# A change to a kernel

A Trainium2 kernel in Tile. Each change is traced through the code before it is run; then its result is given, and at the end why.

## The inputs

From the reference program:

~~~python
D_MODEL = 1024
BATCH = 1
SEQ = 512
DEPTH = 1
DEC_BATCH = 8
DEC_SEQ = 8
PAST_LEN = 4096
PAGE_SIZE = 128
D_MIX = D_MODEL
LRU_WIDTH = D_MIX // 2
LRU_HEADS = 8
LRU_HEAD_DIM = LRU_WIDTH // LRU_HEADS
LRU_C = 8.0
CONV_W = 4
POOL_WIDTH = D_MIX - LRU_WIDTH
POOL_WINDOWS = (2, 4, 8, 16)
POOL_GROUPS = len(POOL_WINDOWS)
POOL_GROUP_DIM = POOL_WIDTH // POOL_GROUPS
POOL_MAX = max(POOL_WINDOWS)
D_FF = 2816
MEM_LEN = 256
XA_HEADS = 4
XA_HEAD_DIM = D_MODEL // XA_HEADS
EPS = 1e-6
kernel_name = "hymba_rglru_pool_macaron_memxattn_step"
~~~

The reference program's inputs, by name, type and shape:

~~~text
x_prompt: float32 [1, 512, 1024]
x_sample: float32 [8, 8, 1024]
mem_prompt: float32 [1, 256, 1024]
state_conv: float32 [1, 8, 3, 512]
state_lru: float32 [1, 8, 512]
state_pool: float32 [1, 8, 15, 512]
cache_mem_k: float32 [1, 8, 256, 4, 256]
cache_mem_v: float32 [1, 8, 256, 4, 256]
ffn1_norm: float32 [1, 1024]
ffn1_w_gate: float32 [1, 1024, 2816]
ffn1_w_up: float32 [1, 1024, 2816]
ffn1_w_down: float32 [1, 2816, 1024]
mix_norm: float32 [1, 1024]
w_in: float32 [1, 1024, 1536]
conv_w: float32 [1, 4, 512]
conv_b: float32 [1, 512]
lru_wa: float32 [1, 8, 64, 64]
lru_ba: float32 [1, 512]
lru_wx: float32 [1, 8, 64, 64]
lru_bx: float32 [1, 512]
lru_lambda: float32 [1, 512]
pool_w: float32 [1, 4, 128, 128]
pool_scale: float32 [1, 512]
w_out: float32 [1, 1024, 1024]
xattn_norm: float32 [1, 1024]
mem_norm: float32 [1, 1024]
xattn_wq: float32 [1, 1024, 1024]
xattn_wk: float32 [1, 1024, 1024]
xattn_wv: float32 [1, 1024, 1024]
xattn_wo: float32 [1, 1024, 1024]
ffn2_norm: float32 [1, 1024]
ffn2_w_gate: float32 [1, 1024, 2816]
ffn2_w_up: float32 [1, 1024, 2816]
ffn2_w_down: float32 [1, 2816, 1024]
final_norm: float32 [1024]
~~~

## The kernel

This version passes the check below. Parts that the changes do not touch are left out, as marked.

~~~python
from collections import deque
from contextlib import ExitStack
import concourse.bass as bass
import concourse.tile as tile
from concourse import mybir
from concourse.masks import make_identity
from concourse._compat import with_exitstack
F32 = mybir.dt.float32
F32R = mybir.dt.float32r
AF = mybir.ActivationFunctionType
ALU = mybir.AluOpType
AX = mybir.AxisListType
PSUM = bass.MemoryType.PSUM
P = 128
DC = 8
TP, TS = 512, 64
T = TP + TS
HT = T // 2
# ... lines 19 to 23 left out
TAIL = ((0, 320), (320, T))
WARM = 6
WRB, WSB = 6, 4
KP = DC // 2
# ... lines 28 to 30 left out
NB, ST = 8, 8
# ... lines 32 to 34 left out
CN = CE - (CW - 1)
LB, PB = 12, 4
PW = 15
PS = TP + PW
PE_ = PS + NB * (ST + PW)
WINS = (2, 4, 8, 16)
ML = 256
XH, HD = 4, 256
EPS = 1e-6
NEG = {"g1": 0, "g2": 1, "gx": 0}
_C = {}
_n = 0
for _name, _w in (
    ("g1", 8), ("gm", 8), ("gx", 8), ("g2", 8), ("gf", 8), ("gk", 8),
    ("cw", 16), ("cb", 4), ("ba", 4), ("bx", 4), ("lam", 4), ("ps", 4), ("ic", 15),
):
    _C[_name] = _n
    _n += _w
NCONST = _n
NSTATE = LC * NB * 3 + LC * NB + LC * NB * PW
O_PC, O_SC = 0, 12
O_PL, O_SL = 108, 112
O_PP, O_SP = 144, 204
NSMALL = 684
@with_exitstack
def hybrid_step(ctx, tc, a):
    nc = tc.nc
    v, s, te = nc.vector, nc.scalar, nc.tensor
    const = ctx.enter_context(tc.tile_pool(name="const", bufs=1))
    wp = ctx.enter_context(tc.tile_pool(name="wp", bufs=WSB))
    rows = ctx.enter_context(tc.tile_pool(name="rows", bufs=2))
    now, ends = {}, {}
    def begin(name, **kw):
        cm = tc.tile_pool(name=name, reuse_waits="tile", **{"bufs": 1, **kw})
        now[name] = cm.__enter__()
        ends[name] = cm
        return now[name]
    def end(*names):
        for name in names:
            ends.pop(name).__exit__(None, None, None)
            now.pop(name)
    def f(ap):
# ... lines 77 to 84 stand in the diff
        c = _C[name] + i
        return cst[:, c:c + 1]
    x = const.tile([P, DC, T], F32, name="x")
    pair_ = const.tile([P, 2], F32, name="ones")
    ones, eps = pair_[:, 0:1], pair_[:, 1:2]
    v.memset(ones, 1.0 / (DC * P))
    v.memset(eps, EPS)
    ident = const.tile([P, P], F32, name="ident")
    make_identity(nc, ident)
    mean = const.tile([P, P], F32R, name="mean")
    v.tensor_scalar(mean, ident, 0.0, 1.0 / (DC * P), op0=ALU.mult, op1=ALU.add)
    neg = const.tile([P, 2, DC], F32, name="neg")
    def negate(*names):
        for name in names:
            v.tensor_scalar(neg[:, NEG[name], :], cst[:, _C[name]:_C[name] + DC], -1.0, None, op0=ALU.mult)
    negate("g1", "g2")
    def ncol(name, i=0):
        return neg[:, NEG[name], i:i + 1]
    s.activation(rows.tile([P, T], F32, tag="acc", bufs=1, name="table")[:, :1], ones, AF.Sqrt)
    begin("ff", space=PSUM)
    chain, latest, pinned = [None], [None], [False]
    def after_(i, j):
        tc.add_manual_dep(i.ins, j.ins.name, mybir.DependencyInfo(
            mybir.DependencyClass.NoSync, mybir.DependencyReason.DATA), reason="order")
    def mm(*args, **kw):
        i = te.matmul(*args, **kw)
        latest[0] = i.ins
        if "ff" in now or pinned[0]:
            if chain[0] is not None:
                tc.add_manual_dep(i.ins, chain[0].name, mybir.DependencyInfo(
                    mybir.DependencyClass.NoSync, mybir.DependencyReason.DATA), reason="order")
            chain[0] = i.ins
        return i
    warm = now["ff"].tile([P, 512], F32, tag="u", bufs=2, name="warm")
    for _ in range(WARM):
        mm(warm[:, :P], lhsT=ident, rhs=ident, start=True, stop=True)
    scratch = ctx.enter_context(tc.tile_pool(name="scratch", bufs=1, space=bass.MemoryType.DRAM))
    dsum = [scratch.tile([NQ, P, 2, 2 * P], F32, name=f"dsum{i}") for i in range(FAST)]
    jobs = deque()
    for i in range(FAST * NQ):
        w = a["f2_d"][i // NQ, i % NQ].rearrange("p b k n -> p b (k n)")
        jobs.append((dsum[i // NQ][i % NQ], w[:, 0:2, :], w[:, 3:4, :].to_broadcast([P, 2, 2 * P])))
    added = deque()
    def background(n=1):
        for _ in range(min(n, len(jobs) + len(added))):
# ... lines 130 to 141 left out
    def split(hi, lo, src, scale=None):
        if scale is None:
            i = cast[0] = s.copy(hi, src)
            if first[0] is not None:
                after_(i, first[0])
            return v.tensor_tensor(out=lo, in0=src, in1=f(hi), op=ALU.subtract)
        s.activation(hi, src, AF.Copy, scale=scale)
        return v.scalar_tensor_tensor(out=lo, in0=src, scalar=scale, in1=f(hi), op0=ALU.mult, op1=ALU.subtract)
    def panel(dram, n, m, name, behind=None, load_behind=None):
        raw = wp.tile([P, n, m], F32, tag="wr", bufs=WRB, name=f"wr_{name}")
# ... lines 152 to 154 left out
        hi = wp.tile([P, n, m], F32R, tag="wh", name=f"wh_{name}")
        lo = wp.tile([P, n, m], F32R, tag="wl", name=f"wl_{name}")
        i = split(hi, lo, raw)
# ... lines 158 to 160 left out
    def mm3(out, w, xx, first, last):
        (wh, wl), (xh, xl) = w, xx
        steps = ((wh, xh), (wh, xl), (wl, xh))
        for i, (lhs, rhs) in enumerate(steps):
            for o, r in zip(out, rhs):
                mm(o, lhsT=lhs, rhs=r, start=first and i == 0, stop=last and i == 2)
    def outs(ps, n=HT):
        return [ps[:, h, :n] for h in range(2)]
    def project(ps, w, xx, order=range(DC), hs=(0, 1), first=True, last=True):
        order = list(order)
        for i, k in enumerate(order):
            mm3([ps[:, h, :HT] for h in hs], (w[0][:, k, :], w[1][:, k, :]),
                [[t[:, k, h * HT:(h + 1) * HT] for h in hs] for t in xx],
                first and i == 0, last and i == len(order) - 1)
    def operand(name, pool):
        return [pool.tile([P, DC, T], F32R, tag="A", bufs=2, name=f"{name}{i}") for i in "hl"]
    class Norm:
        def __init__(self, gain, name, pool):
            self.gain, self.name = gain, name
            self.xx = operand(name, pool)
            self.acc = rows.tile([P, T], F32, tag="acc", bufs=1, name=f"acc_{name}")
        def split(self, j):
            split(self.xx[0][:, j, :], self.xx[1][:, j, :], x[:, j, :], col(self.gain, j))
        def add(self, j):
            self.split(j)
# ... lines 186 to 192 left out
    def square_sum(acc, j, c0=0, c1=T):
        if j == 0:
            s.activation(acc[:, c0:c1], x[:, j, c0:c1], AF.Square)
        else:
            sq = rows.tile([P, T], F32, tag="sq", name="sq")[:, :c1 - c0]
            s.activation(sq, x[:, j, c0:c1], AF.Square)
            v.tensor_add(acc[:, c0:c1], acc[:, c0:c1], sq)
# ... lines 200 to 202 left out
    def row_factor(accs, name, ps, n=T, parts=2):
        offs = blocks(n, parts)
        k = len(offs)
        ps = ps[:, 512 - k:512]
        u, y, q = (rows.tile([P, 8], F32, tag=f"rf{i}", bufs=1, name=f"rf{i}_{name}")[:, :k] for i in range(3))
        for i, o in enumerate(offs):
            for j, part in enumerate(accs):
                mm(ps[:, i:i + 1], lhsT=part[:, o:o + P], rhs=ones, start=j == 0, stop=j == len(accs) - 1)
        s.activation(y, ps, AF.Sqrt, bias=eps)
        v.tensor_scalar(u, ps, EPS, None, op0=ALU.add)
# ... lines 213 to 219 left out
    def row_factor_wide(acc, name, n=T):
        h = n // 2
        ps = bank(f"mw_{name}")
        r = rows.tile([P, n], F32, tag=f"rstd{n}", bufs=1, name=f"rstd_{name}")
        parts_ = [rows.tile([P, T], F32R, tag="sq", name=f"acc{q}_{name}")[:, :n] for q in "hl"]
        split(*parts_, acc)
        for i in range(2):
            for k, q in enumerate(parts_):
                te.matmul(ps[:, i, :h], lhsT=mean, rhs=q[:, i * h:(i + 1) * h], start=k == 0, stop=k == 1)
        u, y = (rows.tile([P, T], F32, tag="sq", name=f"{q}_{name}")[:, :n] for q in ("var", "t"))
        v.tensor_scalar(halves(u), ps[:, :, :h], EPS, None, op0=ALU.add)
# ... lines 231 to 237 left out
    def spread(q, name, n=T):
        h = n // 2
        pr = bank(f"rs_{name}")
        for i, o in enumerate(blocks(n)):
            te.matmul(pr[:, o // h, o % h:o % h + P], lhsT=q[:, i:i + 1].to_broadcast([P, P]), rhs=ident,
                      start=True, stop=True)
        r = rows.tile([P, n], F32, tag=f"rstd{n}", bufs=1, name=f"rstd_{name}")
        s.copy(halves(r), pr[:, :, :h])
        return r
    class HalfNorm(Norm):
        def __init__(self, gain, name, pool, acc=True, tiles=None):
# ... lines 249 to 251 left out
            self.acc = rows.tile([P, T], F32, tag="acc", bufs=1, name=f"acc_{name}") if acc else None
        def part(self, q, p, b):
            return self.xx[q][p // 2][:, p % 2, b, :]
        def split(self, j):
            b = N11 + 2 * (j % 2)
            hi, lo = (q[j // 4][:, j // 2 % 2, b:b + 2, :] for q in self.xx)
            split(hi, lo, halves(x[:, j, :]), ncol(self.gain, j))
        def sums(self, p, t):
            hi, lo = (q[p // 2][:, p % 2] for q in self.xx)
            c1, c2 = 2 * p, 2 * p + 1
            x11, x12 = (x[:, c1, h * HT:(h + 1) * HT] for h in range(2))
            x22 = x[:, c2, HT:]
            b = halves(rows.tile([P, T], F32, tag="sq", name=f"b_{self.name}{p}"))
            b12, b22 = b[:, 0, :], b[:, 1, :]
            t1, t2, t3 = (t[:, i, :] for i in range(3))
            s.activation(b12, x12, AF.Copy, scale=col(self.gain, c1))
            s.activation(b22, x22, AF.Copy, scale=col(self.gain, c2))
            v.scalar_tensor_tensor(out=t1, in0=x11, scalar=ncol(self.gain, c1), in1=b12, op0=ALU.mult, op1=ALU.add)
            v.tensor_sub(t2, b22, t1)
            v.tensor_sub(t3, b12, b22)
            split(hi[:, T1:T3 + 1, :], lo[:, T1:T3 + 1, :], t)
        def last(self, i, t):
            self.last_sum(i, t)
            self.last_split(i, t)
        def last_split(self, i, t):
            hi, lo = (q[i] for q in self.xx)
            split(hi[:, :, T4, :], lo[:, :, T4, :], t)
# ... lines 279 to 285 left out
    def product(out, w, n, b, start):
        for k in range(KP):
            for i, (qw, qx) in enumerate(((0, 0), (0, 1), (1, 0))):
                mm(out, lhsT=w(qw, k), rhs=n.part(qx, k, b), start=start and k == 0 and i == 0,
                   stop=k == KP - 1 and i == 2, skip_group_check=True)
    def ffn(name, n, fp, turn, plain, head=False):
        wstd, wgu, wq, wd = (a[f"{name}_{q}"] for q in ("s", "gu", "d", "dp"))
        def single(tag, nm_):
            return now["ff"].tile([P, 512], F32, tag=tag, bufs={"u": 2, "d": 4}.get(tag, 1), name=nm_)
        def small_tile(nm_):
            return fp.tile([P, HT], F32, tag="pc", bufs=2, name=nm_)
        def full_tile(nm_):
            return fp.tile([P, T], F32, tag="e", bufs=3, name=nm_)
        def raw_tile(nm_):
            return wp.tile([P, 2, KP, P], F32, tag="wr", bufs=WRB, name=nm_)
# ... lines 301 to 309 left out
        def pieces(ps, sb):
            return [(q[:, :HT], sb[:, h * HT:(h + 1) * HT]) for h, q in enumerate(ps)]
        def cols(ps):
            return [q[:, :HT] for q in ps]
        def std_out(i, pg, pu):
            e = full_tile("e")
            for (p, q), (_, rr) in zip(pieces(pg, e), pieces(pg, r)):
# ... lines 317 to 322 left out
        raws, W = {}, {}
        out_ = [None]
        def parts_of(src, nm_):
            w = [wp.tile([P, 2, KP, P], F32R, tag=tag, name=f"{tag}_{nm_}") for tag in ("wh", "wl")]
            split(*w, src)
            if out_[0] is not None and nm_ == "e":
                after_(cast[0], out_[0])
            return [lambda q, k, i=i: w[q][:, i, k, :] for i in range(2)]
        def load_11(f, behind=None):
            if f < FFC:
                raws[f] = [raw_tile("r0")]
                i = nc.sync.dma_start(raws[f][0], wgu[f - plain, :, 0:2])
                if behind is not None:
                    after_(i, behind)
        def load_12(f, behind=None):
            if f < FFC:
                raws[f].append(raw_tile("r1"))
                i = nc.sync.dma_start(raws[f][1][:, 0], wgu[f - plain, :, 2])
                if behind is not None:
                    after_(i, behind)
        def sum_eh(f):
            if f < FFC:
                r0, r1 = raws[f]
                i = v.tensor_add(r1[:, 1], r0[:, 0], r0[:, 1])
                if head and f == plain:
                    after_(i, row_done)
                nc.gpsimd.dma_start(r0[:, 0], wgu[f - plain, :, 3], accum_op=ALU.add)
        def load_22(f):
            if f < FFC:
                raw22[f] = wp.tile([P, KP, P], F32, tag="wr", bufs=WRB, name="r22")
                nc.sync.dma_start(raw22[f], wgu[f - plain, :, 3])
        def prepare_e(f):
            if f < FFC:
                W[f] = {}
                W[f]["E"], W[f]["11"] = parts_of(raws[f][0], "e")
        def prepare_g(f):
            if f < FFC:
                r0, r1 = raws[f]
                v.tensor_add(r0[:, 1], r0[:, 1], r0[:, 0])
                v.tensor_add(r0[:, 0], r0[:, 1], r1[:, 0])
                W[f]["G"], W[f]["F"] = parts_of(r0, "g")
        def prepare_h(f):
            if f < FFC:
                W[f]["12"], W[f]["H"] = parts_of(raws.pop(f)[1], "h")
        def prepare_22(f):
            w = [wp.tile([P, KP, P], F32R, tag=tag, name=f"{tag}_22") for tag in ("wh", "wl")]
            split(*w, raw22.pop(f))
            W[f]["22"] = lambda q, k: w[q][:, k, :]
# ... lines 371 to 373 left out
        def fetch(i):
            if i < len(panels) and i not in fetched:
# ... lines 376 to 378 left out
                fetched[i] = wp.tile([P, fg, P], F32, tag="wr", bufs=WRB, name=f"wr_d{j}")
                nc.sync.dma_start(fetched[i], wd[j, :, c0:c0 + fg, :])
        def make(i, pool=None):
            if i < len(panels) and i not in wdown:
# ... lines 383 to 388 left out
                split(*w, fetched[i])
                wdown[i] = w
        def down(gi, after=None):
            c0, fg = PLAIN[gi]
            pd = {}
            def step(j, k):
# ... lines 395 to 406 left out
                elif k == fg - 1:
                    add = rows.tile([P, T], F32, tag="sq", name="add")
# ... lines 409 to 411 left out
            steps.extend((step, j, k) for j in range(DC) for k in range(fg))
        def go(m):
            for _ in range(min(m, len(steps))):
# ... lines 415 to 423 left out
        def build_a(p):
            pair(p)
            hi, lo = pairs[p]
            t = halves(raw[2 * p])
            b11, b12, b22 = t[:, 0, :], t[:, 1, :], raw[2 * p + 1][:, HT:]
            t2[p] = small_tile("t2")
            split(hi[:, N11, :], lo[:, N11, :], b11, -1.0)
# ... lines 431 to 433 left out
            split(hi[:, T1:T3 + 1:2, :], lo[:, T1:T3 + 1:2, :], t)
            split(hi[:, T2, :], lo[:, T2, :], t2[p])
        def build_b(p):
            (hi, lo), b2 = pairs[p], raw[2 * p + 1]
            b21 = b2[:, :HT]
            split(hi[:, N21:N22 + 1, :], lo[:, N21:N22 + 1, :], halves(b2), -1.0)
            v.tensor_sub(b21, b21, t2[p])
            split(hi[:, T4, :], lo[:, T4, :], b21)
        def build_plain(f):
            if f // 2 not in pairs:
                pair(f // 2)
            split(*hidden(f), raw[f])
# ... lines 446 to 461 left out
        def ensure(n):
            while made[0] < min(n, 4 * FAST * NQ):
                i, k = divmod(made[0], 4)
                w = [fp.tile([P, 2, 2, P], F32R, tag=tag, bufs=3, name=f"{tag}{i}{k}") for tag in ("dh", "dl")]
                names = (("E", "11"), ("F", "12"), ("H", "G"), ("22",))[k]
                if k == 3:
                    split(*(q[:, 0] for q in w), draw.pop(i))
                else:
                    if k == 1:
                        v.tensor_add(slot(i, 1), slot(i, 1), slot(i, 0))
                    elif k == 0 and head:
# ... lines 473 to 479 left out
                    split(*w, td[:, j:j + 2] if j < 3 else td[:, 0:4:3])
# ... lines 481 to 484 left out
                for b, nm_ in enumerate(names):
                    dparts[i, nm_] = [q[:, b] for q in w]
                made[0] += 1
        def quick(g):
            ps = {}
            def put(i, nm_, b, out, start):
                w = dparts.pop((i, nm_))
                for k in range(2):
                    for m, (qw, qx) in enumerate(((0, 0), (0, 1), (1, 0))):
                        mm(out, lhsT=w[qw][:, k, :], rhs=pairs[2 * g + k][qx][:, b, :],
                           start=start and k == 0 and m == 0, stop=k == 1 and m == 2, skip_group_check=True)
            def take(dst, src, sign):
                taken[0] = s.activation(dst, src, AF.Copy, scale=0.5 * sign)
            def s11(i):
                ensure(4 * i + 2)
                ps[i] = cols([single("d", q) for q in ("dU", "dC", "dA", "dD")])
                U, C, A, D = ps[i]
                put(i, "11", N11, U, True)
                s.copy(A, U)
            def sE(i):
                U, C, A, D = ps[i]
                put(i, "E", T1, C, True)
                t = halves(rows.tile([P, T], F32, tag="acc", bufs=1, name="add_e"))
                take(t[:, 0, :], C, -1)
                take(t[:, 1, :], C, 1)
                j = 2 * (i % NQ)
                nc.gpsimd.dma_start(x[:, j:j + 2, HT:], t, accum_op=ALU.add)
            def sF(i):
                ensure(4 * i + 3)
                U, C, A, D = ps[i]
                put(i, "F", T2, U, False)
                s.copy(D, U)
            def s12(i):
                U, C, A, D = ps[i]
                put(i, "12", N21, A, False)
                ps[i, 1] = rows.tile([P, T], F32, tag="sq", name="add_1")
                take(ps[i, 1][:, :HT], A, -1)
            def sH(i):
                ensure(4 * i + 4)
                U, C, A, D = ps[i]
                put(i, "H", T3, U, False)
                ps[i, 2] = rows.tile([P, T], F32, tag="sq", name="add_2")
                take(ps[i, 2][:, HT:], U, 1)
            def sG(i):
                ensure(4 * i + 5)
                U, C, A, D = ps[i]
                put(i, "G", N22, D, False)
# ... lines 532 to 534 left out
            def s22(i):
                U, C, A, D = ps[i]
                put(i, "22", T4, U, False)
                t = ps.pop((i, 2))
                take(t[:, :HT], U, 1)
                nc.gpsimd.dma_start(x[:, 2 * (i % NQ) + 1, :], t, accum_op=ALU.add)
            for i in range(g * NQ, (g + 1) * NQ):
                steps.extend([(q, i) for q in qs] for qs in ((s11,), (sE,), (sF,), (s12,), (sH,), (sG, s22)))
# ... lines 543 to 546 left out
        if head:
            ws = [[wp.tile([P, DC, P], dt, tag=tag, bufs=bufs, name=f"{tag}_0{i}")
                   for tag, dt, bufs in (("wr", F32, WRB), ("wh", F32R, WSB), ("wl", F32R, WSB))] for i in range(2)]
# ... lines 550 to 554 left out
            for k in range(DC):
                n.split(k)
                if k % 2 == 0:
                    for w, hi, lo in ws:
                        split(hi[:, k:k + 2, :], lo[:, k:k + 2, :], w[:, k:k + 2, :])
                for ps, (_, hi, lo) in zip(ps0, ws):
# ... lines 561 to 571 left out
        third = T // 3
        if head:
            u, y, q = (rows.tile([P, 8], F32, tag=f"rf{i}", bufs=1, name=f"rf{i}_{n.name}")[:, :5] for i in range(3))
            ms = rows.tile([P, T], F32, tag="acc", bufs=1, name=f"ms_{n.name}")[:, :5]
            v.memset(ms, 1.0)
            for i in range(3):
                n.sums(i, ts[i // 2][:, i % 2])
            for i in range(5):
                m = min(P, T - i * P)
# ... lines 581 to 588 left out
        else:
# ... lines 590 to 593 left out
            moves = [(i, 0, P, o) for i, o in enumerate(blocks(T, 3))]
# ... lines 595 to 598 left out
        for i, c0, m, o in moves:
# ... lines 600 to 602 left out
        r = rows.tile([P, T], F32, tag=f"rstd{T}", bufs=1, name=f"rstd_{n.name}")
# ... lines 604 to 607 left out
        if head:
# ... lines 609 to 617 left out
            n.sums(3, ts[1][:, 1])
# ... lines 619 to 634 left out
        before = None
        def fill():
            go(1)
        def finish_chunk(c):
            w, U, g = c
            product(U, w["22"], n, T4, False)
            v.tensor_mul(g[:, :HT], U, g[:, :HT])
        def build(f):
# ... lines 643 to 646 left out
            elif 2 * p + 2 == FFC:
                build_plain(f)
            elif f % 2:
                build_plain(f - 1)
                build_plain(f)
        for f in range(plain, FFC):
            w = W[f]
            U, C, A = (single(tag, f"p{tag}")[:, :HT] for tag in "uca")
            product(U, w["11"], n, N11, True)
            out_[0] = s.copy(A, U)
# ... lines 657 to 663 left out
            product(C, w["E"], n, T1, True)
            e1 = small_tile("e1")
            out_[0] = s.copy(e1, C)
# ... lines 667 to 684 left out
            product(U, w["F"], n, T2, False)
            u2 = small_tile("u2")
            out_[0] = s.copy(u2, U)
# ... lines 688 to 690 left out
            product(C, w["G"], n, N22, False)
            g = full_tile("g")
            v.tensor_add(g[:, HT:], C, u2)
# ... lines 694 to 696 left out
            if f == plain:
                (n.last if head else n.last_split)(0, ts[0][:, :, 0, :])
            product(A, w["12"], n, N21, False)
            v.tensor_mul(g[:, :HT], A, r[:, :HT])
# ... lines 701 to 705 left out
            product(U, w["H"], n, T3, False)
            v.tensor_add(e1, U, e1)
            v.tensor_mul(g[:, HT:], e1, g[:, HT:])
            if f == plain:
                (n.last if head else n.last_split)(1, ts[1][:, :, 0, :])
# ... lines 711 to 719 left out
            before = w, U, g
# ... lines 721 to 725 left out
        after = turn()
# ... lines 727 to 731 left out
        tp = now["tail"]
# ... lines 733 to 737 left out
        i = s.activation(rows.tile([P, T], F32, tag="acc", bufs=1, name="table")[:, :1], ones, AF.Sqrt)
        after_(i, cast[0])
        ws = [wdown[gi * DC + j] for j in range(DC)]
        acc = rows.tile([P, T], F32, tag="acc", bufs=1, name="acc_f")
        pds = {}
        def factors(c0, c1, q):
            pr = single("d", "rs")[:, :c1 - c0]
            for i, o in enumerate(blocks(c1 - c0, 1)):
                mm(pr[:, o:o + P], lhsT=q[:, i:i + 1].to_broadcast([P, P]), rhs=ident, start=True, stop=True)
            return pr
# ... lines 748 to 751 left out
        for c0, c1 in TAIL:
            late = []
            for j in range(DC):
# ... lines 755 to 770 left out
                else:
                    sq = rows.tile([P, T], F32, tag="sq", name="sq")[:, :c1 - c0]
                    s.activation(sq, y, AF.Square)
                    if j < DC - 1 - (c0 > 0):
                        v.tensor_add(acc[:, c0:c1], acc[:, c0:c1], sq)
                    else:
                        late.append(sq)
# ... lines 778 to 781 left out
                if c0 and j == 4:
                    pr = factors(0, c0, q)
                    rb = tp.tile([P, c0], F32, name="rb")
                    s.copy(rb, pr)
                    finish(nc.gpsimd, nc.sync, 0, c0, 6, 8, rb)
                if c0 and j > 3 and j < 7:
                    finish(v, nc.sync, 0, c0, 2 * j - 8, 2 * j - 6, pr)
            before_ = [acc[:, c0:c1], *late]
# ... lines 790 to 792 left out
        pr = factors(c0, c1, q)
        rb = tp.tile([P, c1 - c0], F32, name="rb_1")
        for i in range(3):
            finish(v, nc.sync, c0, c1, 2 * i, 2 * i + 2, pr)
            if i == 0:
                s.copy(rb, pr)
                finish(nc.gpsimd, nc.scalar, c0, c1, 6, 8, rb)
    n1 = HalfNorm("g1", "n1", begin("s1", side="right"), acc=False)
    def to_mixer():
        nonlocal nm
        end("s1")
        nm = Norm("gm", "nm", begin("r1", side="right"))
        return nm.add
    nm = None
    ffn("f1", n1, begin("f1"), to_mixer, STD[0], head=True)
    end("f1", "ff")
    begin("ps", space=PSUM)
    begin("r2", side="right")
    mp = begin("mix")
    if True:
        small = mp.tile([P, NSMALL], F32, name="small")
        yy = operand("y", now["r2"])
# ... lines 815 to 821 left out
        for c0, c1 in ((0, 2 * LC), (2 * LC, 3 * LC)):
            gw = wp.tile([P, c1 - c0, P], F32, tag="wr", bufs=WRB, name="gw")
            nc.sync.dma_start(gw, a["gw"][:, c0:c1, :])
            split(gwh[:, c0:c1, :], gwl[:, c0:c1, :], gw)
# ... lines 826 to 828 left out
        c8, e1, t1, z, z2 = (tiny(q) for q in ("c8", "e1", "t1", "z", "z2"))
        v.tensor_scalar(t1, lam, -1.0, None, op0=ALU.mult)
        v.tensor_tensor(out=e1, in0=lam, in1=t1, op=ALU.max)
        s.activation(e1, e1, AF.Exp, scale=-1.0)
        v.tensor_scalar(t1, t1, 0.0, None, op0=ALU.max)
# ... lines 834 to 842 left out
        v.scalar_tensor_tensor(out=c8, in0=c8, scalar=2.0, in1=t1, op0=ALU.mult, op1=ALU.add)
# ... lines 844 to 864 left out
        ps, us, ucs, ri, aas, hs, es, gs = ({} for _ in range(8))
        roots = []
        def proj(kind, c):
            base = {"l": 0, "g": LC, "p": 2 * LC}[kind]
            ps[kind, c] = bank(f"in_{kind}{c}")
# ... lines 870 to 879 left out
        def lru_conv(c):
# ... lines 881 to 887 left out
            split(uch, ucl, uc)
            ucs[c] = uc, uch, ucl
        CH = CN // 2
        def lru_gates(c):
            uc, *ux = ucs[c]
            ri[c] = []
            for k, bias in ((0, "ba"), (LC, "bx")):
                pg = bank(f"pg{c}_{k}")
                mm3(outs(pg, CH), (gwh[:, k + c, :], gwl[:, k + c, :]),
                    [[q[:, h * CH:(h + 1) * CH] for h in range(2)] for q in ux], True, True)
                g = ltemp(f"ri{k}_{c}")
                s.activation(halves(g), pg[:, :, :CH], AF.Sigmoid, bias=col(bias, c))
# ... lines 900 to 930 left out
        def pool_delta(c):
            e, win = es[c], WINS[c]
            cur, n = e, 1
            while n < win:
                q = ptemp(PE_, f"pq{c}_{n}")
# ... lines 936 to 939 left out
            d = rows.tile([P, T], F32, tag="sq", name=f"pd{c}")
# ... lines 941 to 948 left out
            split(*es[c], d)
        def pool_out(c):
            po = bank(f"po{c}")
            mm3(outs(po), (gwh[:, 2 * LC + c, :], gwl[:, 2 * LC + c, :]),
                [[q[:, h * HT:(h + 1) * HT] for h in range(2)] for q in es[c]], True, True)
            split(halves(yy[0][:, LC + c, :]), halves(yy[1][:, LC + c, :]), po[:, :, :HT], col("ps", c))
        def gate_in(c):
            gs[c] = ltemp(f"g{c}")[:, :T]
            return v.tensor_mul(halves(gs[c]), ps["g", c][:, :, :HT], halves(r))
        def gate_out(c):
# ... lines 959 to 962 left out
            split(yy[0][:, c, :], yy[1][:, c, :], g)
# ... lines 964 to 969 left out
        for c in range(1, LC):
            proj("l", c)
            lru_in(c)
            if c > 1:
                pool_out(c - 2)
            lru_conv(c - 1)
            if c == 3:
                lru_scan((0, 1))
            pool_delta(c - 1)
            proj("p", c)
            pool_in(c)
            lru_gates(c - 1)
        proj("g", 0)
        gate_in(0)
        pool_out(2)
        lru_conv(3)
        pool_delta(3)
        proj("g", 1)
        gate_in(1)
        proj("g", 2)
        freed = gate_in(2)
        lru_gates(3)
        lru_scan((2, 3))
        pool_out(3)
        proj("g", 3)
        gate_in(3)
        for c in range(LC):
            i = s.activation(gs[c], gs[c], AF.Gelu_apprx_tanh)
            if c > 1:
                after_(i, roots[-1])
        for c in range(LC):
            gate_out(c)
    nc.sync.dma_start(a["o_small"], small)
    end("mix")
    negate("gx")
    xl, xp = begin("xl"), begin("xa")
    spare = [now["r1"].tile([P, DC * T], F32R, tag="A", bufs=2, name=f"nx{i}0") for i in "hl"]
    nx = HalfNorm("gx", "nx", None, tiles=[
        [q[:, :14 * HT].rearrange("p (a b n) -> p a b n", a=2, b=7),
         xl.tile([P, 4096], F32R, tag="S", bufs=2, name=f"nx{i}1")[:, :14 * HT].rearrange(
             "p (a b n) -> p a b n", a=2, b=7)] for i, q in zip("hl", spare)])
# ... lines 1011 to 1020 stand in the diff
                s.activation(macc, mem[j], AF.Square)
            else:
# ... lines 1023 to 1031 stand in the diff
            project(*wos[j], yy, range(LC, DC), last=False)
            if j < 2:
                continue
            for i in range(3) if j == 2 else (j,):
# ... lines 1036 to 1043 stand in the diff
            if j == 5:
                mq = row_factor([macc], "mem", wos[j][0][:, 1, :], ML)
            if j == 6:
                mr = spread(mq, "mem", ML)
                mh, ml = (xp.tile([P, DC, ML], F32R, name=f"m{q}") for q in "hl")
                for i in range(DC):
# ... lines 1050 to 1057 stand in the diff
            for k in range(DC):
                mm3([ps[:, 0, :ML]], (w[0][:, k, :], w[1][:, k, :]), [[mh[:, k, :]], [ml[:, k, :]]],
                    k == 0, k == DC - 1)
            split(kk[:, 0, j, :], kk[:, 1, j, :], ps[:, 0, :ML])
            o = (xp if j % 2 else rows).tile([P, ML], F32, tag="macc" if j % 2 else f"rstd{ML}", bufs=1, name=f"ko{j}")
            s.copy(o, ps[:, 0, :ML])
            nc.scalar.dma_start(a["o_k"][:, j, :], o)
            return ps
        def sample_scores(js, **kw):
            for j in js:
                for g, t in enumerate(keys(j, **kw)):
                    nc.sync.dma_start(t, a["ck"][g, j])
                    for b in range(4):
                        mm(sps[b * 32:(b + 1) * 32, g, :ML], lhsT=z[:, 4 * g + b, j % 2, :],
                                  rhs=t[:, b, :], start=j == 0, stop=j == DC - 1)
        def keys(j, tags=("wr", "wr")):
            return [wp.tile([P, 4, ML], F32, tag=tag, bufs=WRB if tag == "wr" else WSB, name=f"ck{g}{j}")
                    for g, tag in enumerate(tags)]
# ... lines 1076 to 1167 stand in the diff
            for half in range(2):
                w = panel(a["wv"][h, :, half * 4:half * 4 + 4, :], 4, HD, "v")
                for k in range(4):
                    kd = half * 4 + k
                    for m in range(2):
                        ms = slice(m * P, (m + 1) * P)
                        steps = ((mh, 0), (mh, 1), (ml, 0))
                        for i, (lhs, wi) in enumerate(steps):
                            te.matmul(ps[:, m, :HD], lhsT=lhs[:, kd, ms], rhs=w[wi][:, k, :],
                                      start=kd == 0 and i == 0, stop=kd == DC - 1 and i == 2)
            hs_ = slice(h * HD, (h + 1) * HD)
            split(vv[:, 0, :, hs_], vv[:, 1, :, hs_], ps[:, :, :HD])
            o = xtemp(2 * HD, f"vo{h}").rearrange("p (m n) -> p m n", m=2)
            return lambda: (v.tensor_copy(o, ps[:, :, :HD]), nc.scalar.dma_start(a["o_v"][:, :, hs_], o))
        def softmax(pt, ps, n, name):
            mx = xp.tile([P, 4], F32, tag="mx", bufs=2, name=f"mx{name}")
            sm = xp.tile([P, 4], F32, tag="sm", bufs=2, name=f"sm{name}")
            v.tensor_reduce(out=mx[:, :n], in_=ps, op=ALU.max, axis=AX.X)
            v.tensor_scalar(mx[:, :n], mx[:, :n], -(HD ** -0.5), None, op0=ALU.mult)
            for i in range(n):
                s.activation(pt[:, i, :], ps[:, i, :], AF.Exp, bias=mx[:, i:i + 1], scale=HD ** -0.5,
                             accum_out=sm[:, i:i + 1])
            v.reciprocal(sm[:, :n], sm[:, :n])
            for i in range(n):
                v.tensor_scalar(pt[:, i, :], pt[:, i, :], sm[:, i:i + 1], None, op0=ALU.mult)
        def prompt_scores(h):
            ps = bank(f"s{h}")
            pv = ps.rearrange("p a (b n) -> p (a b) n", n=ML)
            for t in range(4):
                tsl = slice(t * P, (t + 1) * P)
                for e in range(2):
                    j = 2 * h + e
                    mm3([pv[:, t, :]], (qq[0][:, j, tsl], qq[1][:, j, tsl]),
                        [[kk[:, 0, j, :]], [kk[:, 1, j, :]]], e == 0, e == 1)
            softmax(prob[h % 2], pv, 4, f"p{h}")
        pps = {}
        def prompt_turn(h):
            pt = prob[h % 2]
            tp = bank(f"t{h}")
            for m in range(2):
                for t in range(4):
                    te.transpose(tp[:, m, t * P:(t + 1) * P], pt[:, t, m * P:(m + 1) * P], ident)
            pp = xl.tile([P, 2, 2, TP], F32R, tag="S", bufs=2, name=f"pp{h}")
            for m in range(2):
                split(pp[:, 0, m], pp[:, 1, m], tp[:, m])
            pps[h] = pp
        def prompt_values(h):
            pp = pps[h]
            po = bank(f"o{h}")
            for e in range(2):
# ... lines 1218 to 1222 left out
                split(qq[0][:, j, :TP], qq[1][:, j, :TP], po[:, e, :])
        def sample_turn():
            tp = bank("st")
# ... lines 1226 to 1229 left out
        def sample_values(b):
            g, q = divmod(b, 4)
            ps = bank(f"sv{b}")
            for m in range(2):
                t = wp.tile([P, XH * HD], F32, tag=("wh", "wl")[m], name=f"cv{b}{m}")
# ... lines 1235 to 1242 left out
        def sample_out(g):
            for e in range(2):
                for hl in range(XH):
                    src = ot[:, e, :].rearrange("p (b n) -> p b n", b=4)[:, :, hl * 40:hl * 40 + ST]
                    c0 = TP + g * 4 * ST
                    dst = [q[:, 2 * hl + e, c0:c0 + 4 * ST].rearrange("p (b k) -> p b k", k=ST) for q in qq]
                    split(dst[0], dst[1], src)
        wos = [None] * DC
        def ahead(j):
            wos[j] = wos[j] or (bank(f"xo{j}"), panel(a["wo"][j], DC, P, "x"))
        def out(j, ks, hs, first, last):
            ahead(j)
            project(*wos[j], qq, ks, hs, first, last)
        mem_v(0)()
        sample_scores((DC - 2, DC - 1), tags=("wh", "wl"))
        at = now["r1"].tile([P, DC * T], F32, tag="A", bufs=2, name="at")
        prob = [at[:, i * 4 * ML:(i + 1) * 4 * ML].rearrange("p (t n) -> p t n", n=ML) for i in range(2)]
        c0 = 8 * ML
        pst = at[:, c0:c0 + 2 * ML].rearrange("p (g n) -> p g n", n=ML)
        pss = at[:, c0 + 2 * ML:c0 + 4 * ML].rearrange("p (g m n) -> p g m n", g=2, m=2)
        so = [at[:, c0 + (4 + i) * HD:c0 + (5 + i) * HD] for i in range(4)]
        softmax(pst, sps[:, :, :ML], 2, "s")
# ... lines 1265 to 1267 left out
        prompt_turn(0)
        copy()
        sample_values(0)
        for h in range(1, XH):
            sample_values(2 * h - 1)
            prompt_values(h - 1)
            if h == 2:
                ot = bank("ot0")
                for b in range(4):
                    sample_back(b)
                sample_out(0)
            prompt_scores(h)
            sample_values(2 * h)
            if h < XH - 1:
                copy = mem_v(h + 1)
                prompt_turn(h)
                copy()
                if h == XH - 2:
                    first[0] = cast[0]
        sample_values(7)
        out(0, range(6), (0,), True, False)
        ot = bank("ot1")
        for b in range(4, 8):
            sample_back(b)
        sample_out(1)
        prompt_turn(3)
        out(1, range(6), (0,), True, False)
        prompt_values(3)
        first[0] = None
        end("xa", "xl")
        n2 = HalfNorm("g2", "n2", begin("s2"))
        for j in range(DC):
            if j < 2:
                out(j, range(6), (1,), True, False)
                out(j, range(6, 8), (0, 1), False, True)
            else:
                out(j, range(8), (0, 1), True, True)
            if j < DC - 1:
                ahead(j + 1)
            ps = wos[j][0]
            v.tensor_add(halves(x[:, j, :]), ps[:, :, :HT], halves(x[:, j, :]))
            n2.add(j)
# ... lines 1310 to 1316 stand in the diff
        begin("tail")
    ffn("f2", n2, begin("f2", side="right"), to_tail, STD[1])
    end("f2", "tail", "ff")
_OUTS = {
    "o_y": (P, DC, T),
    "o_small": (P, NSMALL),
    "o_k": (P, DC, ML),
    "o_v": (P, 2, XH * HD),
}
def _inputs(i):
    import numpy as np
    def panels(w, m=P):
        k, n = w.shape
        return w.reshape(k // P, P, n // m, m).transpose(2, 1, 0, 3)
    def chunks(w):
        w = w.reshape(*w.shape[:-1], -1, P)
        return np.moveaxis(w, (-1, -2), (0, 1))
    def flat(w):
        return w.reshape(P, -1)
    i = {k: np.asarray(q) for k, q in i.items()}
    l0 = {k: q[0] for k, q in i.items() if not k.startswith(("x_", "mem_prompt", "final"))}
    out = {}
    xs = np.concatenate([i["x_prompt"][0], i["x_sample"].reshape(TS, DC * P)], axis=0)
    out["xT"] = chunks(xs)
    out["xs"] = xs
    out["memT"] = chunks(i["mem_prompt"][0])
    inv = np.broadcast_to(1.0 / np.arange(1, PW + 1, dtype=np.float32), (P, PW))
    out["consts"] = np.concatenate(
        [flat(chunks(q)) for q in (l0["ffn1_norm"], l0["mix_norm"], l0["xattn_norm"], l0["ffn2_norm"],
                                   i["final_norm"], l0["mem_norm"])]
        + [flat(chunks(l0["conv_w"]).transpose(0, 2, 1))]
        + [flat(chunks(l0[q])) for q in ("conv_b", "lru_ba", "lru_bx", "lru_lambda", "pool_scale")]
        + [inv], axis=1)
    out["states"] = np.concatenate(
        [flat(chunks(l0["state_conv"])), flat(chunks(l0["state_lru"])), flat(chunks(l0["state_pool"]))], axis=1)
    def diag(w):
        o = np.zeros((LC, P, P), w.dtype)
        for c in range(LC):
            for k in range(2):
                o[c, k * 64:(k + 1) * 64, k * 64:(k + 1) * 64] = w[2 * c + k]
        return o
    gw = np.concatenate([diag(l0["lru_wa"]), diag(l0["lru_wx"]), l0["pool_w"]], axis=0)
    out["gw"] = gw.transpose(1, 0, 2)
    for n in (1, 2):
# ... lines 1361 to 1363 left out
        gu = gu[m:].reshape(FFC - m, 2, P, KP, 2, P).transpose(0, 2, 1, 4, 3, 5)
        out[f"f{n}_gu"] = gu.reshape(FFC - m, P, 4, KP, P)[:, :, [2, 0, 1, 3]]
# ... lines 1366 to 1372 left out
    q = panels(l0["xattn_wq"]).reshape(KP, 2, P, KP, 2, P).transpose(0, 2, 1, 4, 3, 5)
    out["wqs"] = q.reshape(KP, P, 4, KP, P)[:, :, [2, 0, 1, 3]]
# ... lines 1375 to 1377 left out
    ck = l0["cache_mem_k"].reshape(2, 4, ML, DC, P)
# ... lines 1379 to 1381 left out
def _outputs(o):
    import numpy as np
    y = o["o_y"].transpose(2, 1, 0).reshape(T, DC * P)
# ... lines 1385 to 1388 left out
    k = o["o_k"].transpose(2, 1, 0).reshape(1, 1, ML, XH, HD)
    vv = o["o_v"].transpose(1, 0, 2).reshape(1, 1, ML, XH, HD)
# ... lines 1391 to 1410 left out
~~~

## The check

Each version is built for the chip and then run in the instruction-level simulator with its race detector on. The run must end, and the outputs must be finite and agree with the reference within bounds. A version can fail by a data race, a semaphore race, a deadlock, NaN or inf, wrong values, a read of memory that it has not written, or a refusal by the build. The simulator fills memory that was never written with NaN and refuses most reads of bytes that still belong to an earlier tile. Tile gives a tile its slot at its first write; tiles of one tag take their slots in the order in which the code first writes them, while other ready work may be reordered; a deadlock over slots is found when the kernel is built.

## Change 1, to the kernel above

~~~diff
--- before.py
+++ after.py
@@ -77,8 +77,11 @@
         return ap.bitcast(F32)
     def halves(ap):
         return ap.rearrange("p (h n) -> p h n", h=2)
+    banks = [0]
     def bank(name):
-        return now["ps"].tile([P, 2, 512], F32, tag="ps", bufs=4, name=name)
+        banks[0] += 1
+        pool, bufs = ("ps", 4) if "pr" not in now else ("ps", 3) if banks[0] % 4 else ("pr", 1)
+        return now[pool].tile([P, 2, 512], F32, tag="ps", bufs=bufs, name=name)
     cst = const.tile([P, NCONST], F32, name="cst")
     nc.scalar.dma_start(cst, a["consts"])
     def col(name, i=0):
@@ -1011,10 +1014,9 @@
     if True:
         def xtemp(n, name):
             return rows.tile([P, T], F32, tag="sq", name=name)[:, :n]
-        memh = [wp.tile([P, DC // 2, ML], F32, tag="wr", bufs=WRB, name=f"mem{i}") for i in range(2)]
-        mem = [memh[i // 4][:, i % 4, :] for i in range(DC)]
-        for i in range(2):
-            nc.sync.dma_start(memh[i], a["memT"][:, 4 * i:4 * i + 4, :])
+        raw_ = xp.tile([P, 4 * ML * KP], F32, tag="kk", name="mem")
+        mem = [raw_[:, i * ML:(i + 1) * ML] for i in range(DC)]
+        nc.sync.dma_start(raw_[:, :DC * ML].rearrange("p (c n) -> p c n", c=DC), a["memT"])
         macc = xp.tile([P, ML], F32, tag="macc", name="macc")
         def mem_square(j):
             if j == 0:
@@ -1023,9 +1025,8 @@
                 sq = rows.tile([P, ML], F32, tag="sq", name="msq")
                 s.activation(sq, mem[j], AF.Square)
                 v.tensor_add(macc, macc, sq)
-        def halves_sums(i):
-            t = wp.tile([P, 2, KP, P], F32, tag="wr", bufs=WRB, name=f"t_nx{i}").rearrange("p a k n -> p (a k n)")
-            nx.sums(i, t[:, :3 * HT].rearrange("p (a n) -> p a n", a=3))
+        def sums_in(t, c0):
+            return t[:, c0:c0 + 3 * HT].rearrange("p (a n) -> p a n", a=3)
         wos = []
         for j in range(DC):
             wos.append((bank(f"wo{j}"), panel(a["w_out"][j], DC, P, "o", freed if j else None)))
@@ -1036,8 +1037,8 @@
                 project(*wos[i], yy, range(LC), first=False)
                 v.tensor_add(halves(x[:, i, :]), wos[i][0][:, :, :HT], halves(x[:, i, :]))
                 nx.add(i)
-                if i in (1, 3):
-                    halves_sums(i // 2)
+                if i in (1, 3, 5):
+                    nx.sums(i // 2, sums_in(raw_, DC * ML + (i // 2 % 2) * 3 * HT))
             for i in range(3 * j - 6, min(3 * j - 3, DC)):
                 mem_square(i)
             background()
@@ -1050,8 +1051,9 @@
                     v.scalar_tensor_tensor(out=mem[i], in0=mem[i], scalar=col("gk", i), in1=mr,
                                            op0=ALU.mult, op1=ALU.mult)
                     split(mh[:, i, :], ml[:, i, :], mem[i])
-        qq = operand("q", now["r2"])
-        kk = xp.tile([P, 2, DC, ML], F32R, name="kk")
+        late = now["r2"].tile([P, DC * T], F32, tag="A", bufs=2, name="t_nx")
+        nx.sums(KP - 1, sums_in(late, 0))
+        kk = xp.tile([P, 2, DC, ML], F32R, tag="kk", name="kk")
         def mem_k(j):
             w = panel(a["wk"][j], DC, P, "k")
             ps = bank(f"k{j}")
@@ -1076,92 +1078,94 @@
         raws, W = {}, {}
         def load_q(p):
             if p < KP:
-                r0, r1 = (wp.tile([P, 2, KP, P], F32, tag="wr", bufs=WRB, name=f"q{i}_{p}") for i in "01")
-                r2 = wp.tile([P, KP, P], F32, tag="wr", bufs=WRB, name=f"q2_{p}")
-                nc.sync.dma_start(r0, a["wqs"][p, :, 0:2])
-                nc.sync.dma_start(r2, a["wqs"][p, :, 3])
-                nc.sync.dma_start(r1[:, 0], a["wqs"][p, :, 2])
-                raws[p] = r0, r1, r2
-        def pair_of(src, nm_):
-            w = [wp.tile([P, 2, KP, P], F32R, tag=tag, name=f"{tag}_q{nm_}") for tag in ("wh", "wl")]
-            split(*w, src)
-            return [lambda q, k, i=i: w[q][:, i, k, :] for i in range(2)]
-        def prepare_q(p, what):
+                raws[p] = [wp.tile([P, 2, KP, P], F32, tag="wr", bufs=WRB, name=f"q{i}_{p}") for i in "01"]
+                for i, t in enumerate(raws[p]):
+                    nc.sync.dma_start(t, a["wqs"][p, :, 2 * i:2 * i + 2])
+        def prepare_q(p, *names):
             if p >= KP:
                 return
-            r0, r1, r2 = raws[p]
-            w = W.setdefault(p, {})
-            if what == "e":
-                v.tensor_add(r1[:, 1], r0[:, 0], r0[:, 1])
-                v.tensor_add(r0[:, 0], r0[:, 0], r2)
-                w["E"], w["11"] = pair_of(r0, "e")
-            elif what == "g":
-                v.tensor_add(r0[:, 1], r0[:, 1], r0[:, 0])
+            r0, r1 = raws[p]
+            src = r0
+            if names == ("22",):
+                src = r1[:, 1:2]
+            elif names == ("H", "11"):
+                v.tensor_add(r1[:, 1], r0[:, 0], r1[:, 1])
+                v.tensor_add(r0[:, 0], r0[:, 0], r0[:, 1])
+            elif names == ("12", "E"):
+                src = r1
+            else:
+                v.tensor_add(r0[:, 1], r0[:, 1], r1[:, 1])
                 v.tensor_add(r0[:, 0], r0[:, 1], r1[:, 0])
-                w["G"], w["F"] = pair_of(r0, "g")
-            elif what == "h":
-                w["12"], w["H"] = pair_of(r1, "h")
-            else:
-                t = [wp.tile([P, KP, P], F32R, tag=tag, name=f"{tag}_q22") for tag in ("wh", "wl")]
-                split(*t, r2)
-                w["22"] = lambda q, k: t[q][:, k, :]
-                del raws[p]
+            w = [wp.tile([P, len(names), KP, P], F32R, tag=tag, name=f"{tag}_q{names[0]}") for tag in ("wh", "wl")]
+            split(*w, src)
+            for i, nm_ in enumerate(names):
+                W.setdefault(p, {})[nm_] = lambda q, k, i=i: w[q][:, i, k, :]
         def query_out(q, j):
             split(qq[0][:, j, :TP], qq[1][:, j, :TP], q[:, :TP])
             h = j // 2
             v.tensor_copy(z[:, :, j % 2, h * ST:(h + 1) * ST], q[:, TP:].rearrange("p (b k) -> p b k", k=ST))
         def query(p):
             w = W[p]
-            t0, t1 = bank(f"qu{p}"), bank(f"qc{p}")
-            U, A, C = t0[:, 0, :HT], t0[:, 1, :HT], t1[:, 0, :HT]
+            U, C, A = (now["pq"].tile([P, 512], F32, tag=tag, bufs=2, name=f"q{tag}{p}")[:, :HT] for tag in "uca")
             q0, q1 = (xtemp(T, f"q{2 * p + e}") for e in range(2))
             product(U, w["11"], nx, N11, True)
             s.copy(q0[:, :HT], U)
-            prepare_q(p, "h")
             product(C, w["E"], nx, T1, True)
             s.copy(q1[:, HT:], C)
-            prepare_q(p, "22")
-            if p:
-                sample_scores((2 * p - 2, 2 * p - 1))
             product(U, w["F"], nx, T2, False)
             s.copy(q0[:, HT:], U)
             product(A, w["12"], nx, N21, True)
             v.tensor_add(q0[:, :HT], A, q0[:, :HT])
+            if p == 0:
+                for i in range(2):
+                    t = late[:, (3 + 2 * i) * HT:(5 + 2 * i) * HT].rearrange("p (a n) -> p a n", a=2)
+                    nx.last(i, t)
+                qq.extend(operand("q", now["r2"]))
+            prepare_q(p + 1, "22")
             product(U, w["H"], nx, T3, False)
             v.tensor_add(q1[:, HT:], U, q1[:, HT:])
+            prepare_q(p + 1, "H", "11")
             product(C, w["G"], nx, N22, False)
             v.tensor_add(q0[:, HT:], C, q0[:, HT:])
+            if p:
+                sample_scores((2 * p - 2, 2 * p - 1))
             nc.gpsimd.memset(z, 0.0)
             v.scalar_tensor_tensor(out=q0, in0=q0, scalar=-1.0, in1=r, op0=ALU.mult, op1=ALU.mult)
             query_out(q0, 2 * p)
-            prepare_q(p + 1, "e")
-            prepare_q(p + 1, "g")
+            prepare_q(p + 1, "12", "E")
             product(U, w["22"], nx, T4, False)
             v.tensor_mul(q1[:, HT:], q1[:, HT:], r[:, HT:])
             v.tensor_mul(q1[:, :HT], U, r[:, :HT])
             query_out(q1, 2 * p + 1)
+            prepare_q(p + 1, "G", "F")
             load_q(p + 2)
         for j in range(DC):
             mem_k(j)
             if j == 2:
                 r = nx.rstd_wide()
-            if j in (1, 3):
-                halves_sums(j // 2 + 2)
-            if j == 4:
+            if j == 3:
                 load_q(0)
+            if j == 5:
+                load_q(1)
+                prepare_q(0, "22")
             if j == 6:
-                prepare_q(0, "e")
-            if j > 5:
-                nx.last(j - 6, halves(rows.tile([P, T], F32, tag="sq", name=f"t4_nx{j}")))
-        load_q(1)
-        prepare_q(0, "g")
-        sps = bank("ss")
+                prepare_q(0, "H", "11")
+        prepare_q(0, "12", "E")
+        prepare_q(0, "G", "F")
+        end("ps")
+        begin("pr", space=PSUM, side="right")
+        sps = now["pr"].tile([P, 2, 512], F32, tag="ps", bufs=1, name="ss")
+        begin("pq", space=PSUM)
+        qq = []
         z = rows.tile([P, T], F32, tag="acc", bufs=1, name="z")[:, :2 * NB * 4 * ST].rearrange(
             "p (b e k) -> p b e k", b=NB, e=2)
         pinned[0], chain[0] = True, latest[0]
         for p in range(KP):
             query(p)
         pinned[0] = False
+        end("pq")
+        begin("ps", space=PSUM)
+        banks[0] = 0
         vv = now["r1"].tile([P, 2, 2, XH * HD], F32R, tag="A", bufs=2, name="vv")
         def mem_v(h):
             ps = bank(f"v{h}")
@@ -1310,7 +1314,7 @@
             if j % 2:
                 n2.sums(j // 2, now["r1"].tile([P, 3, HT], F32, tag="A", bufs=2, name=f"t_n2{j}"))
     assert not jobs and not added
-    end("r2", "r1", "ps")
+    end("r2", "r1", "ps", "pr")
     begin("ff", space=PSUM)
     def to_tail():
         end("s2")
~~~

### Trace

1. Hunks in order.
 - `bank`: counter `banks`, which picks pool "ps" (4 or 3 slots of 2 banks) or "pr" (1 slot).
 - memory load: two "wr" tiles become one `raw_`, tag "kk" in `xp`; `sums_in` replaces `halves_sums`.
 - output-projection loop: `nx.sums` for pairs 0, 1 and 2 goes into `raw_`.
 - pair 3 goes into `late` (r2, tag "A"); `qq` moves later; `kk` takes tag "kk".
 - query: two raw tiles per p, four prepared panels in a new order, PSUM tags "u", "c", "a" in "pq", later `sample_scores`, and `nx.last` inside query 0.
 - pools: ps closes, pr and pq open, then pq closes and ps reopens.
 - final `end` adds "pr".

2. `raw_` bounds. It holds 4·256·4 = 4096 fp32, 16384 B; `kk` holds 2·8·256 = 4096 words, so the shared tag does not grow. `mem` uses columns 0–2047. The sums start at 2048 and at 2048 + 864 = 2912, and end at 3776. For i = 5, `i // 2 % 2` is 0, so pair 2 rewrites pair 0's columns; that is a tracked write-after-read within one tile. In bounds.

3. Can `kk` wait for ever on `raw_`? The tag has one slot. The last users of `raw_` are `split(mh..., mem[i])` at j = 6 and `nx.sums(2)`, both inside the projection loop. The first write of `kk` is in `mem_k(0)`, later in code, and nothing earlier reads `kk`. The DMA fills all 2048 columns that `mem` names before `mem_square` reads them. No cycle.

4. `late` and `qq` in r2, tag "A", two slots. At `nx.sums(KP - 1, ...)` both yy tiles have had their last read in `project(*wos[i], yy, ...)`, so a slot comes free. `late` columns: sums at 0–863, `nx.last(0)` at 864–1439, `nx.last(1)` at 1440–2015, of 4608. Each `last` tile is [P,2,288], the shape that `hi[:, :, T4, :]` needs. `qq.extend` follows both `last` calls, and the first qq write is `query_out(q0, 0)` further down. One qq tile waits for `late`, whose last reader is already earlier in code. `query_out` reads `qq` by closure after the extension, so the empty list is never indexed.

5. Do `nx.last` in query 0 and q0, q1 fight over "sq"? `rows` has bufs=2 and q0 and q1 hold both slots there. The tile that `last` used to take from "sq" is now in `late`. Printed `last_split` allocates nothing; the body of `last_sum` is left out, so whether it takes an "sq" tile itself cannot be read. This stays a residual risk. T4's only reader, `product(U, w["22"], nx, T4, False)`, comes after both `last` calls.

6. Query algebra. Let s0..s3 be the four slices of wqs. Old: E = s0+s3, 11 = s1, H = s0+s1, F = s0+s1+s3, G = F+s2, 12 = s2, 22 = s3. New, in call order:
 - "22" splits r1[1] = s3 while it is intact.
 - "H","11" sets r1[1] = s0+s3 and r0[0] = s0+s1, then splits r0 = (H, s1).
 - "12","E" splits r1 = (s2, s0+s3).
 - the else branch sets r0[1] = s1+s0+s3 = F and r0[0] = F+s2 = G.
 All seven agree. Calls for p = 0 (j = 5, j = 6, twice after the loop) and for p+1 keep this order. `src = r1[:, 1:2]` matches a [P,1,KP,P] tile. The lambda keeps `w` per call.

7. Panel slots: "wh" and "wl" have 4 each. Entering query 0: 22, H11, 12E, GF. `prepare_q(1, "22")` needs one; 12E had its last reader in `product(A, w["12"], ...)` just above. "H","11" follows H's product, "12","E" follows G's, and "G","F" follows 22's. Each finds one panel dead, and queries 1 and 2 repeat this; query 3 returns on `p >= KP`. Before query 0: at `mem_k(7)` 22 and H11 are live plus one panel, then 12E makes four, and GF takes the slot of k7, whose products lie before. Supply meets demand at every trip.

8. "wr" slots: 6. From j = 5, raws 0 and 1 hold 4, leaving 2 for panels k6 and k7. `load_q(2)` comes after raws 0 are dead. In query 1, raws 2 hold 2 and the keys of `sample_scores((0, 1))` take at most 4. That fits exactly.

9. z and sps. `sample_scores((2p-2, 2p-1))` still precedes `nc.gpsimd.memset(z, 0.0)`, and query p−1 wrote z. The last pair is scored after `mem_v(0)`. The first score matmul has start at j = 0, then accumulates in sps, alone in pr's two banks.

10. PSUM count: "pr" 2 banks; "pq" 3 tags × 2 × 1 bank = 6; total 8. Then ps 3 × 2 + pr 2 = 8. U, C and A now have a bank each, so no group's first matmul can clear another's written bits: the Trainium skill's PSUM page says that a starting matmul clears the whole 2 KiB bank on its quadrants. U runs 11, F, H, 22 with start only on 11; C runs E, G; A runs 12. `bank` is not called while "ps" is absent: `query` and `sample_scores` use pq and sps.

11. Could every fourth bank, in a one-slot pool, lock up? Count from `banks[0] = 0`. v0 is 1. Three lines are left out, but `prompt_turn(0)` and `copy()` need scores 0 and v1's copy, and no printed line calls the sample turn, so likely three calls: 2–4, all after the softmax that last reads sps. Then t0 5, sv0 6; sv1 7, o0 8, s1 9, sv2 10, v2 11, t1 12; sv3 13, o1 14, ot0 15, s2 16, sv4 17, v3 18, t2 19; sv5 20, o2 21, s3 22, sv6 23; sv7 24; xo0 25, ot1 26, t3 27, xo1 28, o3 29, xo2 30.

12. pr gets 4, 8, 12, 16, 20, 24, 28, then xo4 at 32. Each predecessor has its consumer printed before the next, except the sample turn's (left out). xo1 (28) is held until j = 1, and xo4 comes at j = 3. xo0, held over o3 until j = 0, is number 25 and sits in ps; had it been in pr, o3 would have waited on it. In ps, at o3 only xo0 is still needed. v3 held over t2 makes two of three. No cycle.

13. Pool ends: `end("r2", "r1", "ps", "pr")` closes both PSUM pools before "ff" opens, and pq closes before ps reopens. Whether a right side is accepted in PSUM the Trainium skill does not say; no printed line forbids it.

14. Weighing: no printed line gives a fault. The riskiest new access is o3's bank while xo0 is live, closed by `banks[0] = 0`, which puts xo0 at 25, outside pr. What remains open is the hidden body of `last_sum`. The forecast is a pass.

Verdict before the run: it passes the check (chance of passing: 82 in 100).

### Result

The version passed the check. It also gave the right result on a Trainium2 chip.

## Why change 1 passed

A near version deadlocked:

~~~text
DeadlockException: Deadlock detected!
Tile v0_7668 (needed by I-7675, InstMatmult from kernel.py::1178) is waiting for a slot of tag 'ps' of pool 'pr' (bufs=1); all of that tag's slots are held by ss_7086.
Tile cv20_7976 (needed by I-7977, InstDMACopy from kernel.py::1237) is waiting for a slot of tag 'wh' of pool 'wp' (bufs=4); all of that tag's slots are held by cv00_7893, cv10_7907, wh_v_7671, wh_v_7701.
Tile cv21_7982 (needed by I-7983, InstDMACopy from kernel.py::1237) is waiting for a slot of tag 'wl' of pool 'wp' (bufs=4); all of that tag's slots are held by cv01_7899, cv11_7913, wl_v_7672, wl_v_7702.
[cut]
~~~

From that version to this one:

~~~diff
--- before.py
+++ after.py
@@ -1121,4 +1121,5 @@
                     t = late[:, (3 + 2 * i) * HT:(5 + 2 * i) * HT].rearrange("p (a n) -> p a n", a=2)
                     nx.last(i, t)
+                qq.extend(operand("q", now["r2"]))
             prepare_q(p + 1, "22")
             product(U, w["H"], nx, T3, False)
@@ -1156,5 +1157,5 @@
         sps = now["pr"].tile([P, 2, 512], F32, tag="ps", bufs=1, name="ss")
         begin("pq", space=PSUM)
-        qq = operand("q", now["r2"])
+        qq = []
         z = rows.tile([P, T], F32, tag="acc", bufs=1, name="z")[:, :2 * NB * 4 * ST].rearrange(
             "p (b e k) -> p b e k", b=NB, e=2)
@@ -1165,4 +1166,5 @@
         end("pq")
         begin("ps", space=PSUM)
+        banks[0] = 0
         vv = now["r1"].tile([P, 2, 2, XH * HD], F32R, tag="A", bufs=2, name="vv")
         def mem_v(h):
~~~

The tightest place is `ps = bank(f"v{h}")` for v0. `sps` already fills the only slot of pool "pr", and its last readers are in `softmax(pst, sps[:, :, :ML], 2, "s")`, printed after `mem_v(0)()`. `banks[0] = 0` makes v0 call 1, so `banks[0] % 4` sends it to "ps". Every later `bank` call stands after that softmax in the code, those in the three left-out lines before `prompt_turn(0)` included.

Without the reset the counter carries over from earlier calls. The message shows v0 waiting for "pr" (bufs=1) while `ss` holds it, so the carried count had reached a multiple of 4.

The cut message does not print why `ss` stays held. Likely: the softmax writes `pst` inside `at`, which shares r1's tag "A" with `vv`; tiles of a tag are first written in code order, and the first write of `vv` is the split of v0. So v0 waits for ss, ss for the softmax, the softmax for `at`, and `at` for v0. The waits of cv20 and cv21 on "wh" and "wl" look like consequences, since panels `wh_v` and `wl_v` wait on v0's matmuls.

The rule is slot order plus the counter, from code and message. The moved `operand("q", ...)` is likely inert here: a slot is taken at the first write.

The trace in hindsight. Step 11 decided it: "v0 is 1", and calls 2–4 come "all after the softmax that last reads sps". That closes the risk that the message reports, but step 14 credits `banks[0] = 0` with keeping xo0 out of pr and never says that v0 in pr would wait for ss. The message shows v0 as the one at stake. Step 14's own worry is sound too: by step 11's count xo0 and o3 come 24 and 28 calls after v0, so the carried count would have dealt both to pr.

One sentence of step 12 is false: "Each predecessor has its consumer printed before the next, except the sample turn's". The readers of sv5 (20) and sv7 (24) are not printed either, since the rest of `sample_values` stands in left-out lines 1235 to 1242. 

Steps 11 and 12 rest on the three left-out lines before `prompt_turn(0)` and on `sample_back` and the rest of `sample_values`, whose use of banks is not printed; step 5 rests on the unseen body of `last_sum`. The result settles step 13's doubt about a right-side PSUM pool, and shows that `last_sum` caused no failure in this version. The chip run was also right.

To carry over. When a running counter deals tiles between pools, and one single-slot pool already holds a live tile, number the first calls from the counter's real start. Check that none due before that tile's last reader lands in its slot, counting tiles of a shared tag that must be written first.
